# A change to a kernel

A Trainium2 kernel in Tile. Each change is traced through the code before it is run; then its result is given, and at the end why.

## The inputs

From the reference program:

~~~python
D_MODEL = 1024
BATCH = 1
SEQ = 128
DEPTH = 1
DEC_BATCH = 1
DEC_SEQ = 512
PAST_LEN = 128
GRID_W = 64
N_HEADS = 8
HEAD_K = 128
HEAD_V = 128
QK_DIM = N_HEADS * HEAD_K
V_DIM = N_HEADS * HEAD_V
QKV_DIM = 2 * QK_DIM + V_DIM
CHUNK = 64
SHORT_CONV = 5
CONV_DIM = 512
CONV_WIDTH = 31
FF_DIM = ((8 * D_MODEL // 3 + 255) // 256) * 256
IN_DIM = QKV_DIM + V_DIM + 4 * N_HEADS + 2 * CONV_DIM + 2 * D_MODEL
SPLITS = (QKV_DIM, QKV_DIM + V_DIM, QKV_DIM + V_DIM + 4 * N_HEADS,
          QKV_DIM + V_DIM + 4 * N_HEADS + 2 * CONV_DIM)
EPS = 1e-6
kernel_name = "hybrid_deltanet_conformer_diffusion_step"
_first_inputs = setup_inputs
_narrow_inputs = setup_inputs
~~~

The reference program's inputs, by name, type and shape:

~~~text
x_prompt: float32 [1, 128, 1024]
x_sample: float32 [1, 512, 1024]
state_delta: float32 [1, 1, 2, 8, 128, 128]
c: float32 [1, 1024]
c_ctx: float32 [1024]
w_ada: float32 [1, 1024, 6144]
b_ada: float32 [1, 6144]
norm1: float32 [1, 1024]
w_in: float32 [1, 1024, 7200]
conv_qkv: float32 [1, 5, 3072]
a_log: float32 [1, 2, 8]
dt_bias: float32 [1, 2, 8]
norm_o: float32 [1, 128]
w_a_out: float32 [1, 1024, 1024]
conv_dw: float32 [1, 31, 512]
b_dw: float32 [1, 512]
ln_g: float32 [1, 512]
ln_b: float32 [1, 512]
w_b_out: float32 [1, 512, 1024]
w_o: float32 [1, 1024, 1024]
norm2: float32 [1, 1024]
w_gu: float32 [1, 1024, 5632]
w_down: float32 [1, 2816, 1024]
norm_f: float32 [1024]
~~~

## The kernel

This version passes the check below. Parts that the changes do not touch are left out, as marked.

~~~python
import math
from contextlib import ExitStack
from itertools import chain
import concourse.bass as bass
from concourse import mybir
from concourse.masks import make_identity
from concourse._compat import with_exitstack
F32 = mybir.dt.float32
F32R = mybir.dt.float32r
F16 = mybir.dt.float16
I32 = mybir.dt.int32
AF = mybir.ActivationFunctionType
ALU = mybir.AluOpType
PSUM = bass.MemoryType.PSUM
DRAM = bass.MemoryType.DRAM
P = 128
D = 1024
NK = D // P
H = 8
NCH = 5
COLS = 644
HALF = 322
OFF = [0, 130, 258, 386, 514]
SPANS = [(0, 128), (130, 512)]
FF = 2816
NF = FF // P
CW = 31
EPS = 1e-6
NEG = -1.0e30
C_Z, C_AB, C_GLU, C_GATE = 3072, 4096, 4128, 5152
GRP = ((0, 4), (4, 1))
CONV_RATE = 5
PRI_A, PRI_B = 800, 400
def chain_late(make):
    yield from make()
@with_exitstack
def hybrid_step(ctx, tc, I, O, dbg=None):
    nc = tc.nc
    es = ctx.enter_context
    V, S_, G, PE = nc.vector, nc.scalar, nc.gpsimd, nc.tensor
    sb = es(tc.tile_pool(name="sb", bufs=1))
    dr = es(tc.tile_pool(name="dr", bufs=1, space=DRAM))
    ps = es(tc.tile_pool(name="ps", bufs=4, space=PSUM))
    BUFS = {"wr": 2, "wl": 2, "wh": 2, "sub": 3, "H": 4, "K": 4, "Q": 3, "C": 4, "F": 2, "dd": 3, "v2": 3, "S": 1, "y32": 1}
    SIZE = {"wr": 1024, "wl": 1024, "wh": 1024, "sub": 1024, "H": 4 * COLS, "K": 4 * COLS,
            "Q": 4 * COLS, "C": 2 + COLS, "F": COLS, "dd": 256, "v2": 512, "S": 512, "y32": 512}
    def T_(tag, name, dt=F32, cols=None):
        return sb.tile([P, cols or SIZE[tag]], dt, tag=tag, name=name, bufs=BUFS[tag])
    def const(name, shape, dt=F32):
        return sb.tile(list(shape), dt, name=name, bufs=1)
    def mm_ps():
        return ps.tile([P, 512], F32, tag="mm", name="mm")
    def sm_ps(dt=F32):
        return ps.tile([P, 512], dt, tag="sm", name="sm")
    def g3(ap, a):
        return ap.rearrange("p (a b) -> p a b", a=a)
    def bc(ap, shape):
        return ap.to_broadcast(shape)
    def dump(name, ap):
        if dbg is not None and name in dbg:
            nc.sync.dma_start(out=dbg[name], in_=ap.bitcast(F32) if ap.dtype == F32R else ap)
    def split(hi, lo, x, lo_eng=None):
        S_.activation(hi, x, AF.Copy)
        (lo_eng or V).tensor_tensor(out=lo, in0=x, in1=hi.bitcast(F32), op=ALU.subtract)
    def order(ins, before):
        tc.add_manual_dep(ins.ins, before.ins.name,
                          mybir.DependencyInfo(mybir.DependencyClass.NoSync, mybir.DependencyReason.DATA),
                          reason="order")
    def load_w(src, lo_eng=None, after=None):
        a, b = src.shape[1], src.shape[2]
        n = a * b
        wr = T_("wr", "wr")
        ld = nc.sync.dma_start(out=g3(wr[:, :n], a), in_=src)
        if after is not None:
            order(ld, after)
        wh = T_("wh", "wh", F32R)
        wl = T_("wl", "wl", F32R)
        split(wh[:, :n], wl[:, :n], wr[:, :n], lo_eng or G)
        return g3(wh[:, :n], a), g3(wl[:, :n], a)
    def cols_of(w, c0, n=P):
        return w[:, c0:c0 + n].rearrange("(k p) c -> p k c", p=P)
    def proj(w, xh, xl, nk):
        pp = (mm_ps(), mm_ps())
        wh, wl = w
        for kt in range(nk):
            for j, (a, b) in enumerate(((wh, xh), (wh, xl), (wl, xh))):
                for hf in range(2):
                    PE.matmul(pp[hf][:, :HALF], a[:, kt, :],
                              b[kt // 4][:, kt % 4, hf * HALF:(hf + 1) * HALF],
                              start=(kt == 0 and j == 0), stop=(kt == nk - 1 and j == 2))
        return pp
    def halves(pp, ap):
        for hf in range(2):
            yield pp[hf][:, :HALF], ap[:, hf * HALF:(hf + 1) * HALF]
    def rms_scale(out, ss, n):
        V.tensor_scalar(out=out, in0=ss, scalar1=1.0 / n, scalar2=EPS, op0=ALU.mult, op1=ALU.add)
        G.tensor_tensor(out=out, in0=out, in1=bc(mhalf, list(out.shape)), op=ALU.pow)
    x_rows = [I["x_prompt"][0]] + [I["x_sample"][0, 128 * i:128 * i + 128] for i in range(4)]
    w_in, w_ada = I["w_in"][0], I["w_ada"][0]
    wao, wbo, wo, wgu, wd = (I[k][0] for k in ("w_a_out", "w_b_out", "w_o", "w_gu", "w_down"))
    def load_x(n):
        t = T_("Q", f"x{n}")
        x3 = g3(t[:, :2560], NCH)
        c = slice(512 * n, 512 * n + 512)
        nc.sync.dma_start(out=x3[:, 0, :], in_=I["x_prompt"][0][:, c])
        nc.sync.dma_start(out=x3[:, 1:, :], in_=I["x_sample"][0][:, c].rearrange("(i p) c -> p i c", p=P))
        return x3
    rows = T_("dd", "rows")[:, :P]
    G.memset(rows, 0.0)
    for k, (nm, n) in enumerate((("c_ctx", 8), ("c", 8), ("norm1", 8), ("norm2", 8))):
        src = I[nm] if nm == "c_ctx" else I[nm][0]
        nc.sync.dma_start(out=rows[8 * k:8 * k + 8, :], in_=src.rearrange("(a b) -> a b", b=P))
    xs = [load_x(0), load_x(1)]
    ident = const("ident", [P, P])
    make_identity(nc, ident)
    ident16 = const("ident16", [P, P], F16)
    V.tensor_copy(ident16, ident)
    mhalf = const("mhalf", [P, 1])
    G.memset(mhalf, -0.5)
    maskadd = const("maskadd", [P, 2, P])
    off16 = const("off16", [P, 2, P], F16)
    vA = const("colA", [P, 5, 24])
    vB = const("colB", [P, P])
    vC = const("colC", [P, 48])
    modA = const("modA", [P, NK, 2])
    modB = const("modB", [P, NK, 2])
    mod2A = const("mod2A", [P, NK, 2])
    mod2B = const("mod2B", [P, NK, 2])
    sc = const("sc", [P, NK, 32])
    gdr = dr.tile([2, 2, D], F32, name="gdr")
    gcd = dr.tile([2, H, NCH, P], F32, name="gcd")
    ogd = dr.tile([H, P, COLS], F32, name="ogd")
    zd = dr.tile([H, P, COLS], F32, name="zd")
    tgd = dr.tile([2 * NK, P, COLS], F32, name="tgd")
    ucd = dr.tile([4, P, COLS], F32, name="ucd")
    atd = dr.tile([2, 2, NCH, P, 2, P], F32, name="atd")
    pc = sm_ps()
    PE.transpose(pc[:, :P], rows, ident)
    V.tensor_copy(vC[:, :32], pc[:, :32])
    th = const("th", [P, 16])
    S_.activation(th, vC[:, 0:16], AF.Tanh, scale=0.5)
    V.scalar_tensor_tensor(out=th, in0=th, scalar=1.0, in1=vC[:, 0:16], op0=ALU.add, op1=ALU.mult)
    G.memset(sc, 0.0)
    for r in range(2):
        V.tensor_scalar(out=sc[:, :, r], in0=th[:, 8 * r:8 * r + 8], scalar1=0.5, scalar2=None, op0=ALU.mult)
    ss = const("ss", [P, NCH, 2])
    s1 = const("s1", [P, NCH])
    hh = [g3(T_("H", f"hh{q}", F32R), 4) for q in range(2)]
    hl = [g3(T_("H", f"hl{q}", F32R), 4) for q in range(2)]
    xT = [g3(T_("K", f"xT{q}"), 4) for q in range(2)]
    for q in range(2):
        G.memset(xT[q][:, :, 128:130], 0.0)
        G.memset(xT[q][:, :, 642:644], 0.0)
    for n in range(2):
        for i in range(NCH):
            junk = T_("C", "junk")
            S_.activation(junk[:, :512], xs[n][:, i, :], AF.Square, accum_out=ss[:, i, n:n + 1])
    V.tensor_tensor(out=s1, in0=ss[:, :, 0], in1=ss[:, :, 1], op=ALU.add)
    rms_scale(s1, s1, D)
    for n in range(2):
        for i in range(NCH):
            V.tensor_scalar(out=xs[n][:, i, :], in0=xs[n][:, i, :], scalar1=s1[:, i:i + 1], scalar2=None,
                            op0=ALU.mult)
            pt = sm_ps()
            for k in range(4):
                PE.transpose(pt[:, 128 * k:128 * k + 128], xs[n][:, i, 128 * k:128 * k + 128], ident)
            dst = xT[n][:, :, OFF[i]:OFF[i] + P]
            if i % 2 == 0:
                S_.activation(dst, g3(pt, 4), AF.Copy)
            else:
                V.tensor_copy(dst, g3(pt, 4))
    for pr in range(4):
        ws = []
        for j in range(2):
            w = T_("K" if j == 0 else "Q", f"wada{pr}{j}")[:, :2048].rearrange("p (k c) -> p k c", k=NK)
            nc.sync.dma_start(out=w, in_=cols_of(w_ada, 1024 * j + 256 * pr, 256))
            ws.append(w)
        br = T_("dd", "br")[:, :P]
        for g in range(4):
            j, k = g // 2, g % 2
            c0 = 1024 * j + 256 * pr + 128 * k
            nc.sync.dma_start(out=br[32 * g:32 * g + 32, :], in_=I["b_ada"][0, c0:c0 + P].partition_broadcast(32))
        pa = sm_ps()
        for kk in range(NK):
# ... lines 185 to 188 left out
        V.tensor_tensor(out=br, in0=pa[:, :P], in1=br, op=ALU.add)
        pt = sm_ps()
        PE.transpose(pt[:, :P], br, ident)
        for k in range(2):
# ... lines 193 to 196 left out
            xk = xT[kt // 4][:, kt % 4, :]
            for r, (c0, n) in enumerate(SPANS):
                v = xk[:, c0:c0 + n]
                V.tensor_scalar(out=v, in0=v, scalar1=modA[:, kt, r:r + 1], scalar2=modB[:, kt, r:r + 1],
                                op0=ALU.mult, op1=ALU.add)
# ... lines 202 to 210 left out
    split(wabh, wabl, wabr.rearrange("p a b -> p (a b)"))
    pp = proj((g3(wabh, NK), g3(wabl, NK)), hh, hl, NK)
    abT = T_("F", "abT")
    for s, d in halves(pp, abT):
        S_.activation(d, s, AF.Copy)
    rows2 = T_("dd", "rows2")
    G.memset(rows2[96:128, :P], 0.0)
# ... lines 218 to 230 left out
    V.tensor_scalar(out=vB[:, 0:124], in0=pv[:, 128:252], scalar1=0.5, scalar2=None, op0=ALU.mult)
    V.tensor_copy(vB[:, 124:128], pv[:, 252:256])
    V.tensor_scalar(out=vC[:, 32:41], in0=pv[:, 256:265], scalar1=0.5, scalar2=None, op0=ALU.mult)
    NY = NCH * 32
    tx = T_("F", "tx")
    dtb = const("dtb", [P, 16])
    nc.sync.dma_start(out=dtb, in_=I["dt_bias"][0].rearrange("a b -> (a b)").partition_broadcast(P))
    ex = tx[:, :NY + 16]
    nc.sync.dma_start(out=ex[:, NY:], in_=I["a_log"][0].rearrange("a b -> (a b)").partition_broadcast(P))
    y = tx[:, 256:256 + NY].rearrange("p (a b c) -> p a b c", a=NCH, b=2)
    yf = tx[:, 256:256 + NY]
    def exact_exp(out, x, tmp):
        n = x.shape[1]
        k, r, u = (tmp[:, j * n:(j + 1) * n] for j in range(3))
        ki = tmp[:, 3 * n:4 * n].bitcast(I32)
        V.tensor_scalar(out=r, in0=x, scalar1=-87.0, scalar2=87.0, op0=ALU.max, op1=ALU.min)
        V.tensor_scalar(out=k, in0=r, scalar1=1.4426950408889634, scalar2=12582912.0, op0=ALU.mult, op1=ALU.add)
        V.tensor_scalar(out=k, in0=k, scalar1=12582912.0, scalar2=None, op0=ALU.subtract)
        V.scalar_tensor_tensor(out=r, in0=k, scalar=-0.693359375, in1=r, op0=ALU.mult, op1=ALU.add)
        V.scalar_tensor_tensor(out=r, in0=k, scalar=2.12194440e-4, in1=r, op0=ALU.mult, op1=ALU.add)
        V.tensor_scalar(out=ki, in0=k, scalar1=127.0, scalar2=8388608.0, op0=ALU.add, op1=ALU.mult)
        V.tensor_scalar(out=u, in0=r, scalar1=1.0 / math.factorial(7), scalar2=None, op0=ALU.mult)
        for j in range(6, 0, -1):
            V.scalar_tensor_tensor(out=u, in0=u, scalar=1.0 / math.factorial(j), in1=r, op0=ALU.add, op1=ALU.mult)
        V.scalar_tensor_tensor(out=out, in0=u, scalar=1.0, in1=ki.bitcast(F32), op0=ALU.add, op1=ALU.mult)
    for c0, cn in GRP:
        pt = g3(sm_ps(), 4)
        for c in range(cn):
            PE.transpose(pt[:, c, :], abT[:, OFF[c0 + c]:OFF[c0 + c] + P], ident)
        V.tensor_tensor(out=y[:, c0:c0 + cn, 0, :], in0=pt[:, :cn, 0:16], in1=bc(dtb.unsqueeze(1), [P, cn, 16]),
                        op=ALU.add)
        V.tensor_scalar(out=y[:, c0:c0 + cn, 1, :], in0=pt[:, :cn, 32:48], scalar1=-1.0, scalar2=None, op0=ALU.mult)
    V.scalar_tensor_tensor(out=ex[:, :NY], in0=yf, scalar=-1.0, in1=yf, op0=ALU.mult, op1=ALU.min)
    etmp = T_("sub", "etmp")
# ... lines 265 to 267 left out
    V.tensor_scalar(out=u, in0=e, scalar1=2.0, scalar2=None, op0=ALU.add)
    V.reciprocal(out=u, in_=u)
    V.tensor_tensor(out=s, in0=e, in1=u, op=ALU.mult)
    V.tensor_tensor(out=s2, in0=s, in1=s, op=ALU.mult)
    NT = 8
    V.tensor_scalar(out=u, in0=s2, scalar1=1.0 / (2 * NT + 1), scalar2=None, op0=ALU.mult)
    for k in range(NT - 1, 0, -1):
        V.scalar_tensor_tensor(out=u, in0=u, scalar=1.0 / (2 * k + 1), in1=s2, op0=ALU.add, op1=ALU.mult)
    V.scalar_tensor_tensor(out=u, in0=u, scalar=1.0, in1=s, op0=ALU.add, op1=ALU.mult)
    V.tensor_scalar(out=yf, in0=yf, scalar1=0.0, scalar2=None, op0=ALU.max)
    V.scalar_tensor_tensor(out=yf, in0=u, scalar=2.0, in1=yf, op0=ALU.mult, op1=ALU.add)
    gl_ = T_("dd", "gl")
    NG = 2 * H * NCH
    def v4(ap):
        return ap.rearrange("p (d h c) -> p d h c", d=2, h=H)
    g, lb = gl_[:, 0:NG], gl_[:, NG:2 * NG]
    for d in range(2):
        V.scalar_tensor_tensor(out=v4(g)[:, d].rearrange("p h c -> p c h"), in0=y[:, :, 0, 8 * d:8 * d + 8],
                               scalar=-1.0, in1=bc(ex[:, NY + 8 * d:NY + 8 * d + 8].unsqueeze(1), [P, NCH, H]),
                               op0=ALU.mult, op1=ALU.mult)
        V.tensor_scalar(out=v4(lb)[:, d].rearrange("p h c -> p c h"), in0=y[:, :, 1, 8 * d:8 * d + 8],
# ... lines 289 to 293 left out
    for d in range(2):
        sg = 1 if d == 0 else -1
        a, b = (0, -1) if d == 0 else (0, -1)
        G.affine_select(out=tri[:, 0, d, :], in_=tri[:, 0, d, :], pattern=[[sg, P]], compare_op=ALU.is_ge,
                        fill=0.0, base=0, channel_multiplier=-sg)
        G.affine_select(out=tri[:, 1, d, :], in_=tri[:, 1, d, :], pattern=[[-sg, P]], compare_op=ALU.is_gt,
                        fill=0.0, base=0, channel_multiplier=sg)
        G.affine_select(out=tri[:, 2, d, :], in_=tri[:, 2, d, :], pattern=[[0, P]], compare_op=ALU.is_ge,
                        fill=0.0, base=(63 if d == 0 else -64), channel_multiplier=-sg)
        G.affine_select(out=maskadd[:, d, :], in_=maskadd[:, d, :], pattern=[[sg, P]], compare_op=ALU.is_ge,
                        fill=NEG, base=0, channel_multiplier=-sg)
        o4 = off16[:, d, :].rearrange("p (b r) -> p b r", b=4)
        G.affine_select(out=o4, in_=o4, pattern=[[32 * sg, 4], [0, 32]], compare_op=ALU.is_gt, fill=0.0,
                        base=(0 if d == 0 else -31), channel_multiplier=-sg)
    V.tensor_tensor(out=tri[:, 2], in0=tri[:, 0], in1=tri[:, 2], op=ALU.subtract)
    dec = const("dec", [P, 3, NG])
    bcol, neg_eg = const("bcol", [P, NG]), const("neg_eg", [P, NG])
    gc = const("gc", [P, NG])
    pg = sm_ps()
    for d in range(2):
# ... lines 314 to 320 left out
    V.tensor_tensor(out=bcol, in0=lb, in1=gc, op=ALU.subtract)
    V.tensor_copy(dec[:, 0, :], pg[:, 0:80])
    V.tensor_tensor(out=dec[:, 1, :], in0=pg[:, 80:160], in1=lb, op=ALU.add)
# ... lines 324 to 328 left out
    V.tensor_scalar(out=neg_eg, in0=dec[:, 0, :], scalar1=-1.0, scalar2=None, op0=ALU.mult)
    neg_eg, bcol = v4(neg_eg), v4(bcol)
    pt = sm_ps()
# ... lines 332 to 335 left out
    dump("gc", gc)
    L16 = [const(f"L16{i}", [P, 4, P], F16) for i in range(9)]
    XA = [const(f"XA{i}", [P, 4, P], F16) for i in range(5)]
    XB = [const(f"XB{i}", [P, 4, P], F16) for i in range(5)]
    for t in XB:
        G.memset(t, 0.0)
    def proj_in(col, after=None):
        return proj(load_w(cols_of(w_in, col), after=after), hh, hl, NK)
    def conv_silu(pp, ct, out):
        ci = T_("C", "ci")
        G.memset(ci[:, 0:2], 0.0)
        for s, d in halves(pp, ci[:, 2:]):
            S_.activation(d, s, AF.Copy)
        acc = T_("C", "acc")
        n = 642
        for s, d in halves(pp, acc):
            S_.activation(d, s, AF.Copy, scale=vA[:, 2, ct:ct + 1])
        for k in (0, 1, 3, 4):
            V.scalar_tensor_tensor(out=acc[:, :n], in0=ci[:, k:k + n], scalar=vA[:, k, ct:ct + 1],
                                   in1=acc[:, :n], op0=ALU.mult, op1=ALU.add)
        S_.activation(ci[:, :n], acc[:, :n], AF.Tanh, scale=0.5)
        out = acc if out is None else out
        V.scalar_tensor_tensor(out=out[:, :n], in0=ci[:, :n], scalar=1.0, in1=acc[:, :n], op0=ALU.add, op1=ALU.mult)
        return out
    def t_chunks(src, fn):
        for c0, cn in GRP:
            pt = g3(sm_ps(), 4)
            for c in range(cn):
                PE.transpose(pt[:, c, :], src(c0 + c), ident)
            fn(c0, cn, pt[:, :cn, :])
    sj = const("sj", [P, P], F16)
    class Head:
        pass
    def head_qkv(h, T):
        kt_ = T_("K", "K")
        k3 = kt_.rearrange("p (a b) -> p a b", a=4)
        T.q2 = k3[:, 0, :]
        T.kT, T.ktok, T.vtok = (k3[:, j, :640].rearrange("p (c i) -> p c i", c=NCH) for j in (1, 2, 3))
        ssq = sb.tile([P, 2, NCH], F32, tag="ssq", name="ssq", bufs=4)
        T.rn = rn = sb.tile([P, 2, NCH], F32, tag="rn", name="rn", bufs=4)
        got = G.memset(k3[:, 3, 640:], 0.0)
        def take(j, keep):
            def fn(c0, cn, pt):
                for c in range(cn):
                    S_.activation(sj, pt[:, c, :], AF.Square, accum_out=ssq[:, j, c0 + c:c0 + c + 1])
                if keep is not None:
                    S_.activation(keep[:, c0:c0 + cn, :], pt, AF.Copy)
            return fn
        def norm(j):
            V.tensor_scalar(out=rn[:, j], in0=ssq[:, j], scalar1=4 * EPS, scalar2=None, op0=ALU.add)
            G.tensor_tensor(out=rn[:, j], in0=rn[:, j], in1=bc(mhalf, [P, NCH]), op=ALU.pow)
        k2 = conv_silu(proj_in(1024 + 128 * h, got), 8 + h, None)
        flush()
        yield 7.0
        pp = proj_in(128 * h, got)
        t_chunks(lambda c: k2[:, OFF[c]:OFF[c] + P], take(1, T.ktok))
        norm(1)
        V.tensor_tensor(out=T.ktok, in0=T.ktok, in1=bc(rn[:, 1, :].unsqueeze(2), [P, NCH, P]), op=ALU.mult)
        conv_silu(pp, h, T.q2)
        yield 9.0
        pp = proj_in(2048 + 128 * h, got)
        t_chunks(lambda c: T.q2[:, OFF[c]:OFF[c] + P], take(0, None))
        norm(0)
        t_chunks(lambda c: T.ktok[:, c, :],
                 lambda c0, cn, pt: S_.activation(T.kT[:, c0:c0 + cn, :], pt, AF.Copy))
        v2 = conv_silu(pp, 16 + h, None)
        late.append(lambda: t_chunks(
            lambda c: v2[:, OFF[c]:OFF[c] + P],
            lambda c0, cn, pt: S_.activation(T.vtok[:, c0:c0 + cn, :], pt, AF.Copy, scale=0.5)))
        yield 9.0
    late = []
    def flush():
        while late:
            late.pop(0)()
    def v5(t):
        return t[:, :2560].rearrange("p (d h c i) -> p d h c i", d=2, h=2, c=NCH)
    def pair_prep(p, TT, R, ready):
        Bt = T_("Q", "Bt")
        Bn = v5(Bt)
        Bf = Bt[:, :2560].rearrange("p (n i) -> p n i", n=20)
        for j_ in range(2):
            h = 2 * p + j_
            while not ready(h):
                yield 0
            T = TT[j_]
            cs = {}
            for c in range(NCH):
                dd = g3(T_("dd", "dd"), 2)
                cs[c] = dd
                nc.sync.dma_start(out=dd, in_=gcd[:, h, c].partition_broadcast(P))
                G.tensor_tensor(out=dd, in0=dd, in1=maskadd, op=ALU.add)
                for d in range(2):
                    S_.activation(dd[:, d, :], dd[:, d, :], AF.Exp, bias=bcol[:, d, h, c:c + 1])
            for c0 in range(0, NCH, 2):
                pt = g3(sm_ps(), 4)
                cc = range(c0, min(c0 + 2, NCH))
                for c in cc:
                    j = 2 * (c - c0)
                    PE.matmul(pt[:, j, :], T.kT[:, c, :], T.kT[:, c, :], start=True, stop=True)
                    PE.matmul(pt[:, j + 1, :], T.kT[:, c, :], T.q2[:, OFF[c]:OFF[c] + P], start=True, stop=True)
                for c in cc:
                    j = 2 * (c - c0)
                    V.scalar_tensor_tensor(out=Bn[:, :, j_, c, :], in0=bc(pt[:, j:j + 1, :], [P, 2, P]), scalar=-1.0,
                                           in1=cs[c], op0=ALU.mult, op1=ALU.mult)
                    V.tensor_tensor(out=cs[c], in0=bc(pt[:, j + 1:j + 2, :], [P, 2, P]), in1=cs[c], op=ALU.mult)
                    nc.sync.dma_start(out=atd[p % 2, :, c, :, j_, :].rearrange("d p i -> p d i"), in_=cs[c])
            for d in range(2):
                v = Bn[:, d, j_]
                G.affine_select(out=v, in_=v, pattern=[[0, NCH], [1, P]], compare_op=ALU.not_equal, fill=-1.0,
                                base=0, channel_multiplier=-1)
            yield 12.0
        Cc = T_("sub", "Cc").rearrange("p (n c) -> p n c", n=32)
        G.memset(Cc[:, 20:, :], 0.0)
        for b in range(4):
            r = slice(32 * b, 32 * b + 32)
            S_.activation(Cc[r, 0:10, :], Bf[r, 0:10, 32 * b:32 * b + 32], AF.Copy)
            V.transpose(out=Cc[r, 10:20, :], in_=Bf[r, 10:20, 32 * b:32 * b + 32])
        M = T_("sub", "M").rearrange("p (n c) -> p n c", n=32)
        V.transpose(out=M, in_=Cc.rearrange("p n c -> p c n"))
        Xf = T_("sub", "X")
        X = Xf.rearrange("p (n c) -> p n c", n=32)
        G.affine_select(out=X, in_=M, pattern=[[1, 32], [-1, 32]], compare_op=ALU.is_gt, fill=0.0, base=0,
                        channel_multiplier=0)
        tmp = sb.tile([P, 256], F32, tag="stmp", name="stmp", bufs=1)
        for j in range(1, 31):
            n = 31 - j
            t = tmp[:, :n * j].rearrange("p (r c) -> p r c", r=n)
            (V if p < 2 else G).tensor_tensor(out=t, in0=bc(M[:, j + 1:, j:j + 1], [P, n, j]), in1=bc(X[:, j:j + 1, 0:j], [P, n, j]),
                            op=ALU.mult)
            (V if p < 2 else G).tensor_tensor(out=X[:, j + 1:, 0:j], in0=X[:, j + 1:, 0:j], in1=t, op=ALU.add)
        G.memset(Xf[:, 0:1024:33], 1.0)
        T1 = T_("sub", "T1").rearrange("p (n c) -> p n c", n=32)
        T2 = T_("sub", "T2").rearrange("p (n c) -> p n c", n=32)
        V.transpose(out=T1, in_=X.rearrange("p r c -> p c r"))
        V.transpose(out=T2, in_=X)
        R.Bt, R.Bn, R.T1, R.T2 = Bt, Bn, T1, T2
        yield 25.0
    def pair_inverse(R):
        Bt, Bn, T1, T2 = R.Bt, R.Bn, R.T1, R.T2
        groups = [((0, 4, k % 2, 4 * (k // 2)),) for k in range(4)] + [((0, 2, 0, 8), (2, 2, 1, 8))]
        for k, parts in enumerate(groups):
            G.memset(XA[k], 0.0)
            for o, cnt, d, n0 in parts:
                n0 += 10 * d
                for b in range(4):
                    r = slice(32 * b, 32 * b + 32)
                    for dst, src in ((XA[k], T1 if d == 0 else T2), (XB[k], T2 if d == 0 else T1)):
                        S_.activation(dst[r, o:o + cnt, 32 * b:32 * b + 32],
                                      src[r, :, n0:n0 + cnt].rearrange("p o n -> p n o"), AF.Copy)
            yield 2.0
        Bd = Bt[:, :2560].rearrange("p (d n i) -> p d n i", d=2, n=10)
        def invert(k):
            xa, xb = XA[k], XB[k]
            ct, a, atr = L16[3 * k:3 * k + 3]
            zt, a2, yt, rr = ct, xa, atr, a
            if k < 4:
                d, n0 = k % 2, 4 * (k // 2)
                B4, off = Bd[:, d, n0:n0 + 4, :], off16[:, d:d + 1, :]
                shape = [P, 4, P]
                def v(t):
                    return t
            else:
                B4, off = Bd[:, :, 8:10, :], off16.unsqueeze(2)
                shape = [P, 2, 2, P]
                def v(t):
                    return t.rearrange("p (a b) i -> p a b i", a=2)
            blocks = [B4[:, j, :] if k < 4 else B4[:, j // 2, j % 2, :] for j in range(4)]
            G.tensor_tensor(out=v(ct), in0=B4, in1=bc(off, shape), op=ALU.mult)
            yield
            def mm4(lhs, rhs):
                pt = g3(sm_ps(), 4)
                for j in range(4):
                    PE.matmul(pt[:, j, :], lhs[j], rhs[:, j, :], start=True, stop=True)
                return pt
            def l4(t):
                return [t[:, j, :] for j in range(4)]
            S_.activation(a, mm4(l4(ct), xa), AF.Copy)
            S_.activation(atr, mm4(l4(xa), ct), AF.Copy)
            yield
            V.tensor_tensor(out=zt, in0=mm4(l4(a), xb), in1=xb, op=ALU.add)
            S_.activation(a2, mm4(l4(atr), a), AF.Copy)
            yield
            V.tensor_tensor(out=yt, in0=mm4(l4(a2), zt), in1=zt, op=ALU.add)
# ... lines 519 to 522 left out
            y32 = g3(T_("y32", "y32"), 4)
            S_.activation(y32, ptr, AF.Copy)
            V.tensor_tensor(out=rr, in0=mm4(blocks, y32), in1=bc(ident.unsqueeze(1), [P, 4, P]), op=ALU.add)
            yield
            V.tensor_tensor(out=B4, in0=v(mm4(l4(rr), yt)), in1=v(yt), op=ALU.add)
            yield
        lanes = [invert(k) for k in range(5)]
        while lanes:
            for ln in list(lanes):
                if next(ln, 0) == 0:
                    lanes.remove(ln)
                else:
                    yield 1.5
        R.Y1 = Bn
    def pair_scan(p, TT, R):
        Y1 = R.Y1
        R.oacc = oacc = sb.tile([P, 2, NCH, P], F32, tag="oacc", name="oacc", bufs=1)
        S = None
        seen = set()
        DJ = [(d, j) for d in range(2) for j in range(2)]
        def q4(ap):
            return ap.rearrange("p (d j i) -> p d j i", d=2, j=2)
        for step in range(NCH):
            ck = (0, 0) if step == 0 else (step, NCH - step)
            first = step == 0
            at = q4(aux_at[step % 2])
            for d in range(2):
                nc.sync.dma_start(out=at[:, d], in_=atd[p % 2, d, ck[d]])
            if step == 1:
                S = q4(T_("S", "S"))
                for d in range(2):
                    nc.sync.dma_start(out=S[:, d], in_=I["state_delta"][0, 0, d, 2 * p:2 * p + 2]
                                      .rearrange("h k v -> k h v"))
            if not first:
                r = q4(T_("v2", "r"))
                pr = q4(sm_ps())
                for d, j in DJ:
                    PE.matmul(pr[:, d, j, :], TT[j].kT[:, ck[d], :], S[:, d, j, :], start=True, stop=True)
                for d, j in DJ:
                    c, h = ck[d], 2 * p + j
                    V.scalar_tensor_tensor(out=r[:, d, j, :], in0=pr[:, d, j, :], scalar=neg_eg[:, d, h, c:c + 1],
                                           in1=TT[j].vtok[:, c, :], op0=ALU.mult, op1=ALU.add)
                pq = q4(sm_ps())
                for d, j in DJ:
                    PE.matmul(pq[:, d, j, :], TT[j].q2[:, OFF[ck[d]]:OFF[ck[d]] + P], S[:, d, j, :],
                              start=True, stop=True)
                for d, j in DJ:
                    c, h = ck[d], 2 * p + j
                    if (j, c) not in seen:
                        seen.add((j, c))
                        S_.activation(oacc[:, j, c, :], pq[:, d, j, :], AF.Copy, scale=eg[:, d, h, c:c + 1])
# ... lines 574 to 611 left out
    def pair_out(p, TT, R):
        oacc = R.oacc
        so = sb.tile([P, 3, 2, NCH], F32, tag="so", name="so", bufs=2)
        sso, cq, fo = so[:, 0], so[:, 1], so[:, 2]
        for j in range(2):
            for c in range(NCH):
                S_.activation(sj, oacc[:, j, c, :], AF.Square, accum_out=sso[:, j, c:c + 1])
            V.tensor_scalar(out=cq[:, j, :], in0=TT[j].rn[:, 0, :], scalar1=128.0 ** -0.5, scalar2=None, op0=ALU.mult)
        V.tensor_tensor(out=fo, in0=cq, in1=cq, op=ALU.mult)
        V.tensor_tensor(out=fo, in0=fo, in1=sso, op=ALU.mult)
        V.tensor_scalar(out=fo, in0=fo, scalar1=1.0 / 128, scalar2=EPS, op0=ALU.mult, op1=ALU.add)
        G.tensor_tensor(out=fo, in0=fo, in1=bc(mhalf.unsqueeze(2), [P, 2, NCH]), op=ALU.pow)
        V.tensor_tensor(out=fo, in0=fo, in1=cq, op=ALU.mult)
        for j in range(2):
            V.tensor_tensor(out=oacc[:, j], in0=oacc[:, j], in1=bc(fo[:, j].unsqueeze(2), [P, NCH, P]), op=ALU.mult)
        yield 3.0
        for j in range(2):
            t = T_("C", "onT")
            G.memset(t[:, 128:130], 0.0)
            G.memset(t[:, 642:644], 0.0)
            pl = sm_ps()
            for c in range(1, NCH):
                PE.transpose(pl[:, 128 * c - 128:128 * c], oacc[:, j, c, :], ident)
            S_.activation(t[:, 130:642], pl, AF.Copy, scale=vC[:, 40:41])
            pl = sm_ps()
            PE.transpose(pl[:, :P], oacc[:, j, 0, :], ident)
            S_.activation(t[:, 0:128], pl[:, :P], AF.Copy, scale=vC[:, 40:41])
            nc.sync.dma_start(out=ogd[2 * p + j], in_=t[:, :COLS])
            yield 4.0
    def tap(k, t4):
        return vB[:, 4 * k + t4:4 * k + t4 + 1]
    def glu(t4):
        conv_some(1000)
        u = T_("F", "u")
        tu = T_("C", "tu")[:, :COLS]
        for s, d in halves(proj_in(C_GLU + 512 + 128 * t4), tu):
            S_.activation(d, s, AF.Tanh, scale=0.5)
        yield 7.0
        for hf, (s, d) in enumerate(halves(proj_in(C_GLU + 128 * t4), u)):
            V.scalar_tensor_tensor(out=d, in0=tu[:, hf * HALF:(hf + 1) * HALF], scalar=1.0, in1=s,
                                   op0=ALU.add, op1=ALU.mult)
        conv_q.append(glu_conv(t4, u))
        yield 7.0
    def glu_conv(t4, u):
        acc = T_("F", "uacc")
        V.tensor_scalar(out=acc, in0=u, scalar1=tap(15, t4), scalar2=vB[:, 124 + t4:125 + t4],
                        op0=ALU.mult, op1=ALU.add)
# ... lines 659 to 676 left out
    conv_q = []
    def conv_some(n):
        while n > 0 and conv_q:
            if next(conv_q[0], 0) is None:
                n -= 1
            else:
                conv_q.pop(0)
    def gate_z(h):
        pz = proj_in(C_Z + 128 * h)
        t = T_("C", "tz")[:, :COLS]
        for s, d in halves(pz, t):
            S_.activation(d, s, AF.Tanh, scale=0.5)
        for s, d in halves(pz, t):
            V.scalar_tensor_tensor(out=d, in0=d, scalar=1.0, in1=s, op0=ALU.add, op1=ALU.mult)
        nc.sync.dma_start(out=zd[h], in_=t)
        yield 7.0
    def gate_m(m):
        t = T_("C", "tgt")[:, :COLS]
        for s, d in halves(proj_in(C_GATE + 128 * m), t):
            S_.activation(d, s, AF.Tanh, scale=0.5)
        nc.sync.dma_start(out=tgd[m], in_=t)
        yield 7.0
    def ada_round(r):
        pa = sm_ps()
        for kt in range(NK):
            for hf in range(2):
                w = T_("sub", "wada")
                c0 = 2048 * r + 1024 * hf
                nc.sync.dma_start(out=w, in_=w_ada[128 * kt:128 * kt + 128, c0:c0 + 1024])
                for g in range(2):
                    gg = 2 * hf + g
                    PE.matmul(pa[32 * gg:32 * gg + 32, :], sc[:, kt, :], w[:, 512 * g:512 * g + 512],
                              start=(kt == 0), stop=(kt == NK - 1), tile_position=(0, 32 * gg))
            if kt % 2 == 1:
                yield 4.0
        br = T_("C", "br")[:, :512]
        for g in range(4):
            c0 = 2048 * r + 512 * g
            nc.sync.dma_start(out=br[32 * g:32 * g + 32, :], in_=I["b_ada"][0, c0:c0 + 512].partition_broadcast(32))
        V.tensor_tensor(out=br, in0=pa, in1=br, op=ALU.add)
        pt = g3(sm_ps(), 4)
        for cc in range(4):
            PE.transpose(pt[:, cc, :], br[:, 128 * cc:128 * cc + 128], ident)
        for q in range(2):
            if r == 1:
                V.tensor_copy(mod2B[:, 4 * q:4 * q + 4, :], pt[:, :, 64 + 32 * q:66 + 32 * q])
                nc.sync.dma_start(out=gdr[0, :, 512 * q:512 * q + 512], in_=br[32 * q:32 * q + 2, :])
            else:
                V.scalar_tensor_tensor(out=mod2A[:, 4 * q:4 * q + 4, :], in0=pt[:, :, 32 * q:32 * q + 2], scalar=1.0,
                                       in1=bc(vC[:, 24 + 4 * q:28 + 4 * q].unsqueeze(2), [P, 4, 2]),
                                       op0=ALU.add, op1=ALU.mult)
                nc.sync.dma_start(out=gdr[1, :, 512 * q:512 * q + 512], in_=br[64 + 32 * q:66 + 32 * q, :])
        yield 4.0
    def conv_branch():
        conv_some(1000)
        uc = g3(T_("H", "uc"), 4)
        for t4 in range(4):
            nc.sync.dma_start(out=uc[:, t4, :], in_=ucd[t4])
        for i in range(NCH):
            pt = sm_ps()
            for t4 in range(4):
                PE.transpose(pt[:, 128 * t4:128 * t4 + 128], uc[:, t4, OFF[i]:OFF[i] + P], ident)
            st = sb.tile([P, 10], F32, tag="st", name="st", bufs=2)
            V.bn_stats(out=st[:, 0:6], in_=pt)
            V.bn_aggr(out=st[:, 6:8], in_=st[:, 0:6])
            V.tensor_scalar(out=st[:, 8:9], in0=st[:, 7:8], scalar1=EPS, scalar2=None, op0=ALU.add)
            G.tensor_tensor(out=st[:, 8:9], in0=st[:, 8:9], in1=mhalf, op=ALU.pow)
            z = T_("v2", "zn")
            V.tensor_scalar(out=z, in0=pt, scalar1=st[:, 6:7], scalar2=st[:, 8:9], op0=ALU.subtract, op1=ALU.mult)
            p2 = sm_ps()
            for t4 in range(4):
                PE.transpose(p2[:, 128 * t4:128 * t4 + 128], z[:, 128 * t4:128 * t4 + 128], ident)
            for t4 in range(4):
                S_.activation(uc[:, t4, OFF[i]:OFF[i] + P], p2[:, 128 * t4:128 * t4 + 128], AF.Identity,
                              scale=vC[:, 32 + t4:33 + t4], bias=vC[:, 36 + t4:37 + t4])
            yield 1.5
        G.memset(uc[:, :, 128:130], 0.0)
        G.memset(uc[:, :, 642:644], 0.0)
        sh = [g3(T_("H", "sh", F32R), 4)]
        sl = [g3(T_("H", "sl", F32R), 4)]
        for t4 in range(4):
            t = T_("F", "tsw")
            S_.activation(t, uc[:, t4, :], AF.Tanh)
            V.scalar_tensor_tensor(out=t, in0=t, scalar=1.0, in1=uc[:, t4, :], op0=ALU.add, op1=ALU.mult)
            split(sh[0][:, t4, :], sl[0][:, t4, :], t)
        dump("sconv", sh[0])
        yield 4.0
        for m in range(NK):
            tb = T_("F", "tb")
            nc.sync.dma_start(out=tb, in_=tgd[NK + m])
            for s, d in halves(proj(load_w(cols_of(wbo, 128 * m)), sh, sl, 4), tb):
                V.scalar_tensor_tensor(out=d, in0=d, scalar=1.0, in1=s, op0=ALU.add, op1=ALU.mult)
            nc.sync.dma_start(out=tgd[NK + m], in_=tb)
            yield 4.0
    aux = T_("Q", "aux")
    aux_at = [aux[:, 512 * k:512 * k + 512] for k in range(2)]
    L16 += [aux[:, 1024 + 256 * k:1280 + 256 * k].bitcast(F16).rearrange("p (a b) -> p a b", a=4) for k in range(6)]
    TT = [Head() for _ in range(H)]
    Rs = [Head() for _ in range(4)]
    gates = [gate_z(h) for h in range(H)] + [gate_m(m) for m in range(16)]
    fill = [*gates[:14], glu(0), *gates[14:17], glu(1), *gates[17:20], glu(2), *gates[20:22], glu(3), *gates[22:]]
    fill = chain(*fill)
    done = set()
    def with_priority(gen, off):
        while True:
            with tc.high_priority(offset=off):
                w = next(gen, None)
            if w is None:
                return
            yield w
    def scans():
        for p in range(4):
            T2 = TT[2 * p:2 * p + 2]
            while ("inverse", p) not in done:
                yield 0
            yield from with_priority(pair_scan(p, T2, Rs[p]), PRI_A)
            done.add(("scan", p))
            yield from with_priority(pair_out(p, T2, Rs[p]), PRI_A)
    def preps():
        for p in range(4):
            while p >= 2 and ("scan", p - 2) not in done:
                yield 0
            yield from with_priority(pair_prep(p, TT[2 * p:2 * p + 2], Rs[p], lambda h: ("head", h) in done), PRI_B)
            done.add(("prep", p))
    def inverses():
        for p in range(4):
            while ("prep", p) not in done:
                yield 0
            yield from with_priority(pair_inverse(Rs[p]), PRI_B)
            done.add(("inverse", p))
    def mains():
        for p in range(4):
            while p >= 2 and ("scan", p - 2) not in done:
                w = next(fill, None)
                flush()
                if w is not None:
                    conv_some(CONV_RATE)
                yield w or 0
            for j in range(2):
                for w in head_qkv(2 * p + j, TT[2 * p + j]):
                    conv_some(CONV_RATE)
                    yield w
                done.add(("head", 2 * p + j))
            flush()
        for w in chain(fill, conv_branch(), ada_round(1)):
            conv_some(CONV_RATE)
            yield w
    live = [[g(), 0.0] for g in (scans, inverses, preps, mains)]
    while live:
        st = min(live, key=lambda t: t[1])
        w = next(st[0], None)
        if w is None:
            live.remove(st)
        elif w > 0:
            st[1] += w
        else:
            st[1] = min(t[1] for t in live if t is not st) + 0.01
    oh = [g3(T_("K", f"oh{q}", F32R), 4) for q in range(2)]
    ol = [g3(T_("K", f"ol{q}", F32R), 4) for q in range(2)]
    for h in range(H):
        t = T_("C", "zin")[:, :COLS]
        nc.sync.dma_start(out=t, in_=zd[h])
        on = T_("C", "on")[:, :COLS]
        nc.sync.dma_start(out=on, in_=ogd[h])
        V.tensor_tensor(out=on, in0=on, in1=t, op=ALU.mult)
        split(oh[h // 4][:, h % 4, :], ol[h // 4][:, h % 4, :], on)
    adas = ada_round(2)
    mh = [g3(T_("H", f"mh{q}", F32R), 4) for q in range(2)]
    ml = [g3(T_("H", f"ml{q}", F32R), 4) for q in range(2)]
    for m in range(NK):
        ta, tb = T_("C", "ta")[:, :COLS], T_("F", "tb")
        nc.sync.dma_start(out=ta, in_=tgd[m])
        nc.sync.dma_start(out=tb, in_=tgd[NK + m])
        for s, d in halves(proj(load_w(cols_of(wao, 128 * m)), oh, ol, NK), ta):
            V.scalar_tensor_tensor(out=d, in0=d, scalar=1.0, in1=s, op0=ALU.add, op1=ALU.mult)
        V.tensor_tensor(out=ta, in0=ta, in1=tb, op=ALU.add)
        split(mh[m // 4][:, m % 4, :], ml[m // 4][:, m % 4, :], ta)
        next(adas, 0)
    for _ in adas:
        pass
# ... lines 857 to 862 left out
    V.tensor_scalar(out=g1b, in0=g1b, scalar1=0.5, scalar2=None, op0=ALU.mult)
# ... lines 864 to 868 left out
    def acc_ps():
        return [sm_ps() if i < 4 else mm_ps() for i in range(NCH)]
    def tok_proj(w, row0, nk, n, xh, xl, done, tail, lo_eng=None):
        acc = acc_ps()
        ng = (nk + 1) // 2
        ws = {}
        def mms(i, q):
            c = slice(OFF[i], OFF[i] + P)
            wh, wl = ws[q]
            for k2 in range(wh.shape[1]):
                kt = 2 * q + k2
                for j, (a, b) in enumerate(((xh, wh), (xh, wl), (xl, wh))):
                    PE.matmul(acc[i], a[kt // 4][:, kt % 4, c], b[:, k2, :], start=(kt == 0 and j == 0),
                              stop=(kt == nk - 1 and j == 2))
        for q in range(ng):
            r0 = row0 + 256 * q
# ... lines 885 to 889 left out
        for i in range(NCH):
            for q in range(ng - tail, ng):
                mms(i, q)
            done(i, acc[i])
    def residual(gb_, n, i, pt):
        t = T_("C", "tr")[:, :512]
        xv = x1[n][:, i, :]
        V.tensor_tensor(out=t, in0=pt, in1=gb_[:, 0 if i == 0 else 1, 512 * n:512 * n + 512], op=ALU.mult)
        V.tensor_tensor(out=xv, in0=xv, in1=t, op=ALU.add)
        return t, xv
    def sumsq(t, xv, n, i):
        S_.activation(t, xv, AF.Square, accum_out=ss[:, i, n:n + 1])
        if n == 1:
            s = s1[:, i:i + 1]
            V.tensor_tensor(out=s, in0=ss[:, i, 0:1], in1=ss[:, i, 1:2], op=ALU.add)
            rms_scale(s, s, D)
    def after_wo(n):
        def done(i, pt):
            t, xv = residual(g1b, n, i, pt)
            sumsq(t, xv, n, i)
            if n == 0:
                return
            r = 0 if i == 0 else 1
            c = slice(OFF[i], OFF[i] + P)
            for q in range(2):
                xn = T_("v2", "xn")
                V.tensor_scalar(out=xn, in0=x1[q][:, i, :], scalar1=s1[:, i:i + 1], scalar2=None, op0=ALU.mult)
                pt2 = mm_ps()
                for k in range(4):
                    PE.transpose(pt2[:, 128 * k:128 * k + 128], xn[:, 128 * k:128 * k + 128], ident)
                hf = T_("S" if q == 0 else "y32", "hf")
                for k in range(4):
                    kk = 4 * q + k
                    src, dst = pt2[:, 128 * k:128 * k + 128], hf[:, 128 * k:128 * k + 128]
                    if k % 2 == 0:
                        V.tensor_scalar(out=dst, in0=src, scalar1=mod2A[:, kk, r:r + 1],
                                        scalar2=mod2B[:, kk, r:r + 1], op0=ALU.mult, op1=ALU.add)
                    else:
                        S_.activation(dst, src, AF.Identity, scale=mod2A[:, kk, r:r + 1],
                                      bias=mod2B[:, kk, r:r + 1])
                split(h2h[q][:, :, c], h2l[q][:, :, c], g3(hf, 4))
        return done
    for n in range(2):
        tok_proj(wo, 0, NK, n, mh, ml, after_wo(n), 2)
# ... lines 934 to 940 left out
    def after_down(n, last):
        def done(i, pt):
            t, xv = residual(g2b, n, i, pt)
            if not last:
# ... lines 945 to 970 left out
_INS = ["x_prompt", "x_sample", "state_delta", "c", "c_ctx", "w_ada", "b_ada", "norm1", "w_in",
        "conv_qkv", "a_log", "dt_bias", "norm_o", "w_a_out", "conv_dw", "b_dw", "ln_g", "ln_b",
        "w_b_out", "w_o", "norm2", "w_gu", "w_down", "norm_f"]
_OUTS = {"y_prompt": (1, 128, 1024), "y_sample": (1, 512, 1024),
         "new_state_delta": (1, 1, 2, 8, 128, 128)}
def kernel(**inputs):
# ... lines 977 to 982 left out
    for name in _INS:
        a = np.ascontiguousarray(inputs[name])
        arrays["in_" + name] = a
        ins[name] = nc.dram_tensor("in_" + name, a.shape, mybir.dt.from_np(a.dtype), kind="ExternalInput").ap()
    for name, shape in _OUTS.items():
        outs[name] = nc.dram_tensor("out_" + name, shape, F32, kind="ExternalOutput").ap()
# ... lines 989 to 993 left out
~~~

## The check

Each version is built for the chip and then run in the instruction-level simulator with its race detector on. The run must end, and the outputs must be finite and agree with the reference within bounds. A version can fail by a data race, a semaphore race, a deadlock, NaN or inf, wrong values, a read of memory that it has not written, or a refusal by the build. The simulator fills memory that was never written with NaN and refuses most reads of bytes that still belong to an earlier tile. Tile gives a tile its slot at its first write; tiles of one tag take their slots in the order in which the code first writes them, while other ready work may be reordered; a deadlock over slots is found when the kernel is built.

## Change 1, to the kernel above

~~~diff
--- before.py
+++ after.py
@@ -133,6 +133,7 @@
     zd = dr.tile([H, P, COLS], F32, name="zd")
     tgd = dr.tile([2 * NK, P, COLS], F32, name="tgd")
     ucd = dr.tile([4, P, COLS], F32, name="ucd")
+    hd = dr.tile([4, 4, P, COLS], F32, name="hd")
     atd = dr.tile([2, 2, NCH, P, 2, P], F32, name="atd")
     pc = sm_ps()
     PE.transpose(pc[:, :P], rows, ident)
@@ -366,14 +367,28 @@
     sj = const("sj", [P, P], F16)
     class Head:
         pass
+    def chunked(ap):
+        return ap[:, :640].rearrange("p (c i) -> p c i", c=NCH)
+    def head_tile(T):
+        k3 = T_("K", "K").rearrange("p (a b) -> p a b", a=4)
+        T.q2 = k3[:, 0, :]
+        T.kT, T.ktok, T.vtok = (chunked(k3[:, j, :]) for j in (1, 2, 3))
+        return k3
+    def head_load(h, T):
+        k3 = head_tile(T)
+        nc.sync.dma_start(out=k3[:, 0, :642], in_=hd[h - 4, 0, :, :642])
+        for j in (1, 2, 3):
+            nc.sync.dma_start(out=k3[:, j, :640], in_=hd[h - 4, j, :, :640])
     def head_qkv(h, T):
-        kt_ = T_("K", "K")
-        k3 = kt_.rearrange("p (a b) -> p a b", a=4)
-        T.q2 = k3[:, 0, :]
-        T.kT, T.ktok, T.vtok = (k3[:, j, :640].rearrange("p (c i) -> p c i", c=NCH) for j in (1, 2, 3))
+        spill = h >= 4
         ssq = sb.tile([P, 2, NCH], F32, tag="ssq", name="ssq", bufs=4)
-        T.rn = rn = sb.tile([P, 2, NCH], F32, tag="rn", name="rn", bufs=4)
-        got = G.memset(k3[:, 3, 640:], 0.0)
+        T.rn = rn = sb.tile([P, 2, NCH], F32, tag="rn", name="rn", bufs=8)
+        got = None
+        if not spill:
+            got = G.memset(head_tile(T)[:, 3, 640:], 0.0)
+        def save(j, ap, n=640):
+            if spill:
+                nc.sync.dma_start(out=hd[h - 4, j, :, :n], in_=ap[:, :n])
         def take(j, keep):
             def fn(c0, cn, pt):
                 for c in range(cn):
@@ -388,20 +403,31 @@
         flush()
         yield 7.0
         pp = proj_in(128 * h, got)
-        t_chunks(lambda c: k2[:, OFF[c]:OFF[c] + P], take(1, T.ktok))
+        ktf = T_("F", "ktok") if spill else None
+        ktok = chunked(ktf) if spill else T.ktok
+        t_chunks(lambda c: k2[:, OFF[c]:OFF[c] + P], take(1, ktok))
         norm(1)
-        V.tensor_tensor(out=T.ktok, in0=T.ktok, in1=bc(rn[:, 1, :].unsqueeze(2), [P, NCH, P]), op=ALU.mult)
-        conv_silu(pp, h, T.q2)
+        V.tensor_tensor(out=ktok, in0=ktok, in1=bc(rn[:, 1, :].unsqueeze(2), [P, NCH, P]), op=ALU.mult)
+        save(2, ktf)
+        q2 = conv_silu(pp, h, None if spill else T.q2)
+        save(0, q2, 642)
         yield 9.0
         pp = proj_in(2048 + 128 * h, got)
-        t_chunks(lambda c: T.q2[:, OFF[c]:OFF[c] + P], take(0, None))
+        t_chunks(lambda c: q2[:, OFF[c]:OFF[c] + P], take(0, None))
         norm(0)
-        t_chunks(lambda c: T.ktok[:, c, :],
-                 lambda c0, cn, pt: S_.activation(T.kT[:, c0:c0 + cn, :], pt, AF.Copy))
+        ktT = T_("F", "kT") if spill else None
+        kT = chunked(ktT) if spill else T.kT
+        t_chunks(lambda c: ktok[:, c, :],
+                 lambda c0, cn, pt: S_.activation(kT[:, c0:c0 + cn, :], pt, AF.Copy))
+        save(1, ktT)
         v2 = conv_silu(pp, 16 + h, None)
-        late.append(lambda: t_chunks(
-            lambda c: v2[:, OFF[c]:OFF[c] + P],
-            lambda c0, cn, pt: S_.activation(T.vtok[:, c0:c0 + cn, :], pt, AF.Copy, scale=0.5)))
+        def values():
+            vf = T_("F", "vtok") if spill else None
+            vtok = chunked(vf) if spill else T.vtok
+            t_chunks(lambda c: v2[:, OFF[c]:OFF[c] + P],
+                     lambda c0, cn, pt: S_.activation(vtok[:, c0:c0 + cn, :], pt, AF.Copy, scale=0.5))
+            save(3, vf)
+        late.append(values)
         yield 9.0
     late = []
     def flush():
@@ -794,8 +820,12 @@
             yield from with_priority(pair_out(p, T2, Rs[p]), PRI_A)
     def preps():
         for p in range(4):
-            while p >= 2 and ("scan", p - 2) not in done:
-                yield 0
+            if p >= 2:
+                while ("scan", p - 2) not in done:
+                    yield 0
+                for h in (2 * p, 2 * p + 1):
+                    head_load(h, TT[h])
+                    done.add(("head", h))
             yield from with_priority(pair_prep(p, TT[2 * p:2 * p + 2], Rs[p], lambda h: ("head", h) in done), PRI_B)
             done.add(("prep", p))
     def inverses():
@@ -804,23 +834,23 @@
                 yield 0
             yield from with_priority(pair_inverse(Rs[p]), PRI_B)
             done.add(("inverse", p))
+    def heads(h0, h1):
+        for h in range(h0, h1):
+            yield from head_qkv(h, TT[h])
+            if h < 4:
+                flush()
+                done.add(("head", h))
+    def both(a, b):
+        for w in a:
+            yield w
+            w = next(b, None)
+            if w is not None:
+                yield w
     def mains():
-        for p in range(4):
-            while p >= 2 and ("scan", p - 2) not in done:
-                w = next(fill, None)
-                flush()
-                if w is not None:
-                    conv_some(CONV_RATE)
-                yield w or 0
-            for j in range(2):
-                for w in head_qkv(2 * p + j, TT[2 * p + j]):
-                    conv_some(CONV_RATE)
-                    yield w
-                done.add(("head", 2 * p + j))
+        for w in chain(heads(0, 4), both(heads(4, 8), fill), fill, conv_branch(), ada_round(1)):
+            yield w
             flush()
-        for w in chain(fill, conv_branch(), ada_round(1)):
             conv_some(CONV_RATE)
-            yield w
     live = [[g(), 0.0] for g in (scans, inverses, preps, mains)]
     while live:
         st = min(live, key=lambda t: t[1])
~~~

### Trace

1. Hunks, in order.
   - New DRAM tile `hd` [4,4,P,COLS].
   - `chunked`, `head_tile` and `head_load` are added. `head_load` writes a tile of tag "K" from `hd` on `nc.sync`.
   - `head_qkv`: `spill = h >= 4`. Tag "rn" goes from 4 to 8 buffers. `got` becomes None for spilled heads. `save` writes `hd`.
   - Spilled heads put `ktok`, `kT` and `vtok` in tag "F" (2 slots) and `q2` in tag "C" (4 slots).
   - `preps` loads heads 4 to 7 after scan p-2 and marks them done.
   - `heads`, `both` and `mains` replace the gated loop.

2. Index check. `hd[h - 4, j]` takes 0..3 in both dimensions. `save(0, q2, 642)` reads columns 0..641 of a "C" tile 646 wide, and `out[:, :n]` with n=642 writes them all. The last chunk ends at OFF[4]+128 = 642, so no missing column is read. `chunked` covers 640 columns of a 644-wide "F" tile, and GRP (0,4),(4,1) writes all five chunks. `save(2, ktf)` with `ktf` None does nothing, because `spill` is false. All spilled tiles are F32 and DMA runs between SBUF and DRAM only. These shapes are legal.

3. Names. Scan and prep read `TT[j].kT`, `vtok`, `q2`. For heads 4..7 `head_tile(T)` sets them before `done.add(("head", h))`. `T.rn` is set in `head_qkv` and read by `pair_out`. With all eight heads possibly computed before pair 0 finishes, eight live `rn` tiles are needed, and bufs=8 supplies them.

4. Tag "F", two slots. `kT` is produced from `ktok`, so a head can hold both. Glu also holds two: `u` and `uacc`. Could a `u` be first written between `ktok` and `kT`, leaving both pairs half allocated? `both` takes one fill step after each of the 3 yields of heads 4..7: 12 steps. `fill` begins with `*gates[:14]`, each yielding once, and the gates use tag "C". `glu(0)` is thus reached only after head 7. The order is ktok4, kT4, vtok4, ktok5, and so on. vtok4 takes the slot of ktok4 after the save and the transposes. `*gates[:14]` rules this interleaving out.

5. Tag "C". For head 4 the order is ci_k, k2, tz, ci_q, q2, tz, ci_v, v2. k2 is freed by the transposes in segment 1 and q2 by those in segment 2. Neither needs a later "C" tile before it can be freed. The K and Q projections keep two "mm" tiles while transposes use "sm". No cycle appears.

6. Tag "K", four slots: heads 0..3, then loads 4..7, then `oh`/`ol`. Load 4 needs the slot of head 0, whose last readers belong to scan 0, already traced because of `("scan", p - 2)`. That wait remains.

7. Are the `hd` writes traced before `head_load` reads them? The new `preps` waits for the scan only; nothing waits for `head_qkv(h)`. Clocks: heads 0..3 take 4*25 = 100. Heads 4 and 5 with gates bring the flush of `vtok` 5 to 100+46+39 = 185, and that of head 7 to 277. Prep 0 runs 25→37, 50→62→87. Inverse 0 adds 10 for its five copies. With six lane yields, 5*6*1.5 = 45 more gives about 142. Scan 0 would have to last about 43, and scan 1 would have to end past 277, so each scan needs roughly 62. The yields of `pair_scan` are in left-out lines, as are some of `invert`. The guard rests on cost numbers alone; this stays a possible read of unwritten DRAM.

8. Space. "rn" grows from 4 to 8 tiles of 2*5*4 = 40 bytes. Slots are padded to 32 bytes per partition, so 64 each: growth 256. Is there room? Tagged tiles, in bytes per partition after padding:
   - H 41216, K 41216, Q 30912: 113344.
   - C 4*2592 = 10368, F 2*2592 = 5184: 128896.
   - wr, wl, wh 24576; sub 12288; dd 3072; v2 6144; S 2048; y32 2048: 179072.

9. Constants:
   - ident 512, ident16 256, maskadd 1024, off16 512, colA 480, colB 512, colC 192, four mod tiles 256, sc 1024: 4768.
   - th 64, ss 64, s1 32, mhalf 32, dtb 64: 5024.
   - dec 960, and bcol, neg_eg, gc 960: 6944.
   - nine L16 9216, five XA 5120, five XB 5120: 26400.
   - sj 256, stmp 1024, oacc 5120: 32800.
   - so 2*128 = 256, st 2*64 = 128, ssq 4*64 = 256: 33440.
   - rn 8*64 = 512: 33952.

10. The total is 179072 + 33952 = 213024. The Trainium skill's SBUF page gives 224 KiB active minus 16 KiB of DMA-descriptor scratch: 208 KiB = 212992. The new version is 32 bytes over. With four rn buffers the total is 212768, which fits with 224 bytes left, in agreement with the version that passes. Growth of 256 exceeds the 224 left. Left-out lines can only add tiles. The caveat is that the page writes the usable figure as approximate; without padding the printed sum would be 212544 and would fit.

11. Remaining places. `values` is appended to `late` and flushed by `mains` after the third yield, before `heads` adds `("head", h)` for h<4. `atd[p % 2]` is still rewritten only after scan p-2. The `hd` accesses are on a tile, so saves traced earlier do order the loads.

12. Weighing. The space overrun does not depend on schedule and would be met in the build, before any run. The unguarded `head_load` is second, possible only if the scans are cheap in the generator clock. No slot cycle appears in "F" or "C". The forecast is a build refusal for lack of SBUF, with a margin thin enough to leave doubt.

Verdict before the run: the build refuses it (chance of passing: 30 in 100).

### Result

The version was refused by the build.

~~~text
ValueError: Not enough space for pool "sb" with 208.03125 kb per partition, max_allocated=0 in MemoryType.SB. There was 207.8740234375 kb per partition left
  Pool allocated at kernel.py:41
  line 1020, in kernel: hybrid_step(tc, ins, outs)
~~~

## Trying a fix

Steps 8 to 10 found this: pool "sb" asks 208.03125 kb, their 213024 bytes, against 207.8740234375 kb left, about 212863. The excess is 161, so the 256 added to "rn" is too much. Separately, step 7's unguarded `head_load` also needs a wait for the saves.

~~~diff
--- before.py
+++ after.py
@@ -382,6 +382,5 @@
     def head_qkv(h, T):
         spill = h >= 4
-        ssq = sb.tile([P, 2, NCH], F32, tag="ssq", name="ssq", bufs=4)
-        T.rn = rn = sb.tile([P, 2, NCH], F32, tag="rn", name="rn", bufs=8)
+        T.rn = rn = ssq = sb.tile([P, 2, NCH], F32, tag="rn", name="rn", bufs=8)
         got = None
         if not spill:
@@ -822,5 +821,5 @@
         for p in range(4):
             if p >= 2:
-                while ("scan", p - 2) not in done:
+                while ("scan", p - 2) not in done or ("saved", 2 * p + 1) not in done:
                     yield 0
                 for h in (2 * p, 2 * p + 1):
@@ -840,5 +839,5 @@
             if h < 4:
                 flush()
-                done.add(("head", h))
+            done.add(("head" if h < 4 else "saved", h))
     def both(a, b):
         for w in a:
~~~

Sharing one tile for `ssq` and `rn` drops four padded slots of 64 bytes: 213024 becomes 212768, the total of the passing version. `norm` then works elementwise in place, and rows 0 and 1 stay disjoint. The "saved" mark comes after `mains` has flushed `vtok`, and `mains` waits for nobody, so the guard cannot stall it. The remaining risk is a slot deadlock or a race that the refusal hid. Chance of passing: 77 in 100.

The patched version passed the check.

The run confirms that the pool now fits and that `norm` in place gives right values; the patched version was not run on a chip. The patch cures the overrun for the check and keeps the spill. It gives up the separate `ssq` buffers. By the same count, one [P, 8, 2, NCH] tile for `rn`, 320 bytes for 512, would also fit, with a total of 212832; that form was not run. The "saved" guard was not run alone, so its need is unproven.

## Why change 1 failed

The padded slots of all tags in pool "sb" must together fit the space that the build has left. That rule and the exact limit come from the message. The padding comes from the allocator's rule, and the matching total bears it out. Before the change, `bufs=4` on "rn" kept the pool at 212768 bytes, 95 under the limit. The DRAM tile `hd` takes no SBUF, and the spill tiles reuse tags "F" and "C".

On a chip. The build refuses this version, so no program exists and nothing reaches a chip.

The trace in hindsight. The forecast was right, by the true cause, and steps 8 to 10 decided it. Step 10 has the wrong limit: "208 KiB = 212992", "32 bytes over" and "224 bytes left" should be 212863, 161 over and 95 left. The Trainium skill's SBUF page marks its figure as approximate. The total settles the doubts: padding counts, and the left-out lines add no bytes to the pool. Step 5 names the wrong projections: the Q and V projections hold their two "mm" tiles across transposes, while the K projection goes straight into `conv_silu`. This does not touch the forecast.

Step 7's possible second fault, `head_load` without a wait for the saves, was never run, since the build stopped first. It rests partly on left-out yields of `pair_scan` and `invert`. In the patched version, `("saved", 2 * p + 1) not in done` holds the loads back until the saves are traced, whatever the cost numbers.

To carry over. When a change raises `bufs` of even a tiny tag, or adds or widens a tile, in a nearly full SBUF pool, add up the padded slots in bytes and compare the growth with the spare bytes, treating the page's 208 KiB as approximate.
